# A change to a kernel

A Trainium2 kernel in raw Bass. Each change is traced through the code before it is run; then its result is given, and at the end why.

## The inputs

From the reference program:

~~~python
D_MODEL = 1024
BATCH = 1
SEQ = 256
DEPTH = 2
CTX_LEN = 256
GRID_W = 64
HEAD_DIM = D_MODEL // 16
N_FOURIER_GROUPS = 4
N_NA_HEADS = 4
N_GLA_HEADS = 4
N_GQA_HEADS = 4
N_GQA_KV_HEADS = 2
GQA_GROUP = N_GQA_HEADS // N_GQA_KV_HEADS
GLA_DK = HEAD_DIM // 2
GLA_DV = HEAD_DIM
GLA_GATE_RANK = 16
GLA_TAU = 16.0
GLA_CHUNK = 64
NA_ROWS = 8
NA_COLS = 16
Q_BLOCK = 128
D_FF = 256 * ((8 * D_MODEL // 3 + 255) // 256)
ROPE_THETA = 10000.0
EPS = 1e-6
N_MOD = 9
W_FOURIER = N_FOURIER_GROUPS * HEAD_DIM
W_NA = N_NA_HEADS * HEAD_DIM
W_GLA = N_GLA_HEADS * GLA_DV
W_GQA = N_GQA_HEADS * HEAD_DIM
D_MIX = W_FOURIER + W_NA + W_GLA + W_GQA
D_IN = sum(w for _, w in IN_LAYOUT)
N_META = 16
MIX_WIDTH = D_MODEL
FOX_WIDTH = MIX_WIDTH // 2
RET_WIDTH = MIX_WIDTH - FOX_WIDTH
FOX_HEAD_DIM = 64
FOX_HEADS = FOX_WIDTH // FOX_HEAD_DIM
RET_HEADS = 4
RET_HEAD_DIM = RET_WIDTH // RET_HEADS
D_FF_2 = -(-8 * D_MODEL // (3 * 256)) * 256
BLOCK_Q = 128
RET_CHUNK = 128
def setup_inputs(seed=0):
    out = dict(first_inputs(seed))
    for name, value in second_inputs(seed + 1).items():
        if name != "x":
            out[name + "_2"] = value
    return out
def setup_inputs(seed=0):
    import zlib
    import numpy as np
    out = dict(_drawn_inputs(seed))
    spreads = {}
    factors = {'na_q_norm': 8.0,
     'na_k_norm': 8.0,
     'na_rpb': 8.0,
     'gla_b_gate_f': 7.765,
     'gla_b_gate_b': 7.277,
     'gqa_q_norm': 8.0,
     'gqa_k_norm': 8.0,
     'ret_gn_2': 4.833,
     'ffn_norm_2': 2.835,
     'final_norm_2': 2.667}
    for name, (base, spread) in spreads.items():
        noise = np.random.default_rng([zlib.crc32(name.encode()), seed]).standard_normal(out[name].shape)
        drawn = base * np.exp(spread * noise) if base else spread * noise
        out[name] = jnp.asarray(drawn.astype(out[name].dtype))
    for name, factor in factors.items():
        out[name] = (out[name] * factor).astype(out[name].dtype)
    return out
~~~

## The kernel

This version passes the check below. Parts that the changes do not touch are left out, as marked.

~~~python
import math
from contextlib import ExitStack
import numpy as np
import concourse.bass as bass
import concourse.mybir as mybir
F32 = mybir.dt.float32
F32R = mybir.dt.float32r
I32 = mybir.dt.int32
ALU = mybir.AluOpType
ACT = mybir.ActivationFunctionType
AX = mybir.AxisListType
P = 128
D = 1024
KC = D // P
SEQ = 256
NX, NZ = 256, 256
N1 = NX + NZ
META = 16
# ... lines 19 to 24 left out
HD = 64
RING = 3
MOD_RING = 3
UNIT = 8 * P
# ... lines 29 to 69 left out
C_ONESD, C_SELECT = 0, P
# ... lines 71 to 85 left out
def constants():
# ... lines 87 to 92 left out
    half = np.arange(P) // HD
# ... lines 94 to 96 left out
    for t, at, n in ((c, C_PERM64, HD), (d, C_PERM128, P)):
# ... lines 98 to 111 left out
        at = C_DFTL + t * 2 * SEQ
# ... lines 113 to 154 left out
def build(nc, A, old=None):
    ev = Events(*(old or (None, None)))
    ctx = ExitStack()
    with ctx:
# ... lines 159 to 166 left out
        def sem(name):
            return ctx.enter_context(nc.semaphore(name))
        def made(name, *key, by=1, frees=None, unit=None):
            if name not in ev.sems:
                ev.sems[name] = sem(name)
            ev.count[name] = ev.count.get(name, 0) + by
            ev.table[(name, *key)] = (name, ev.count[name])
            if frees is not None:
                ev.table[("free",) + frees] = (name, ev.count[name])
            if unit is not None:
                ev.table[("unit_used", unit)] = (name, ev.count[name])
            return ev.sems[name], by
        def when(name, *key):
            if ev.counting:
                return high_parts, 1
            family, value = ev.known[(name, *key)]
            if family not in ev.sems:
                ev.sems[family] = sem(family)
            return ev.sems[family], value
        def bank(*key):
            return psum[ev.bank_known.get(key, 0)]
        resid = sb("resid", KC * (META + N1)).rearrange("p (c n) -> p c n", c=KC)
# ... lines 189 to 191 left out
        ring = sb("ring", RING * UNIT).rearrange("p (s n) -> p s n", s=RING)
        high = sb("ring_high", RING * UNIT, F32R)
        low = sb("ring_low", RING * UNIT, F32R)
        high_f = high.bitcast(F32).rearrange("p (s n) -> p s n", s=RING)
        high = high.rearrange("p (s n) -> p s n", s=RING)
        low = low.rearrange("p (s n) -> p s n", s=RING)
# ... lines 198 to 217 left out
        scaled = arena[:, 0:KC * N1].rearrange("p (c n) -> p c n", c=KC)
# ... lines 219 to 239 left out
        sumsq = sb("sumsq", N1)
        rstd = sb("rstd", 2 * N1).rearrange("p (b n) -> p b n", b=2)
# ... lines 242 to 251 left out
        psum = [ctx.enter_context(nc.psum_tensor(f"bank{i}", [P, 512], F32))[:, :] for i in range(8)]
# ... lines 253 to 259 left out
        def cst(at, n=P, rows=P):
            return const[0:rows, at:at + n]
        def cst2(at, n=P, rows=P):
# ... lines 263 to 267 left out
            at = DEPTH * SW1 + l * SW2 + S_L2[name] + j
            return small[0:rows, at:at + 1]
        unit_loaded = [sem(f"unit_loaded{i}") for i in range(RING)]
        high_parts = sem("high_parts")
        low_parts = sem("low_parts")
        BOTH = [(0, 0, NX), (1, NX, N1)]
        ONLY_X = [(0, 0, NX)]
        def after(tag):
            both = [(0, NX, 0, NX), (NX, N1, NX, N1)]
            second = [(0, N2, 0, N2)]
            name, l = tag[0], tag[-1]
# ... lines 279 to 285 stand in the diff
                return [5, 6, 7], both, META, ("ffn2", l), (l, 6)
            if name == "out1":
                return [], [(0, NX, 0, NX)], META, ("ffn2", l), (l, 6)
            if name == "ffn2" and l == 0:
                return [6, 7], both, META, ("ffn1", 1), (1, 0)
            if name == "ffn2":
                return [], [(0, NX, 0, N2)], 0, ("b2", 0), (0, "attn")
            if name == "out2":
                return [], second, 0, ("ffn", l), (l, "ffn")
            return [], second, 0, ("b2", 1) if l == 0 else None, (l + 1, "attn")
# ... lines 296 to 316 left out
        def chunk(v, c):
            return v[c] if isinstance(v, list) else v[:, c]
# ... lines 319 to 322 left out
        def norm_cols(tag, g):
            groups = after(tag)[1]
            return (groups[0][2], groups[-1][3]) if g == "all" else groups[g][2:]
# ... lines 326 to 338 left out
        def first_pairs(l):
# ... lines 340 to 342 left out
            for kind, q, k, c, vcol, at, ready in (
# ... lines 344 to 348 left out
                both = dict(c=c, ready=ready, v_ready=("v_placed", tm, VUNIT1[vcol]), mix=(("out1", l), at))
                out.append(dict(id=(kind + "x", l, c), q=proj1[:, q, 0:NX], k=proj1[:, k, 0:N1],
                                tiles=[(0, P, N1), (P, P, N1)], v=v, kind="na" if kind == "na" else "plain",
                                cols=(0, NX), hi=hi[at][:, 0:NX], lo=lo[at][:, 0:NX], last=l == 1, **both))
                if l == 0:
                    out.append(dict(id=(kind + "z", l, c), q=proj1[:, q, NX:N1], k=proj1[:, k, NX:N1],
                                    tiles=[(0, P, 2 * NZ)], kind="twin", cols=(0, NZ),
                                    v=[(*v[t][0:2], t - 2, 0, NZ) for t in (2, 3)],
                                    hi=hi[at][:, NX:N1], lo=lo[at][:, NX:N1], last=True, **both))
# ... lines 358 to 364 left out
        def fox_pairs(l):
            out = []
            first = META * l
            tiles = [(META, P, META + P), (META + P, P, N2)] if l else [(0, P, P), (P, P, 2 * P), (2 * P, META, N2)]
            spans = ([(P, 0, META, N2), (META, 1, P, P + META), (P, 1, P + META, N2), (META, 2, 2 * P, N2)] if l else
                     [(P, 0, 0, N2), (P, 1, P, N2), (META, 2, 2 * P, N2)])
# ... lines 371 to 406 left out
        block = ctx.enter_context(nc.Block())
        @block.sync
        def _(sp):
            sp.dma_start(c_cols, A["c_cols"].rearrange("p (c s) -> p c s", c=KC)).then_inc(
                *made("c_cols_loaded", 0, by=16))
            sp.dma_start(const[:, 0:C_ONES64], A["consts"][:, 0:C_ONES64]).then_inc(*made("consts_loaded", 0, by=16))
            sp.dma_start(small, A["small"]).then_inc(*made("small_loaded", 0, by=16))
            sp.wait_ge(*when(f"first_mod_loaded{(KC - 1) % FIRST_SLOTS}", KC - 1))
            turns = UNITS // RING
            with sp.Fori(1, turns) as turn:
                for s in range(RING):
                    sp.wait_ge(low_parts, turn * RING + (s + 1 - RING))
                    sp.dma_start(ring[:, s], A["stream"][turn * RING + s]).then_inc(unit_loaded[s], 16)
            for u in range(turns * RING, UNITS):
                sp.wait_ge(low_parts, u - RING + 1)
                sp.dma_start(ring[:, u % RING], A["stream"][u]).then_inc(unit_loaded[u % RING], 16)
            for g in range(2):
                sp.wait_ge(*when("final_norm", (g + 1) * KC // 2 - 1))
                cols = slice(g * KC * NX // 2, (g + 1) * KC * NX // 2)
                sp.dma_start(A["out"][:, cols], xf[:, cols]).then_inc(*made("out_stored", g, by=16))
            sp.wait_ge(*when("out_stored", 1))
        @block.gpsimd
        def _(pool):
            loaded = [2 * KC]
            def mod_loads(upto):
                for n in range(loaded[0], upto):
                    if n >= 2 * KC + MOD_RING:
                        pool.wait_ge(*when("mod_dot", n - MOD_RING))
                    pool.dma_start(mod_ring[:, n % MOD_RING], A["w_mod"][n // (NMOD * KC), n % (NMOD * KC)]).then_inc(
                        *made(f"mod_loaded{n % MOD_RING}", n, by=16))
                loaded[0] = max(loaded[0], upto)
            def norm(tag):
# ... lines 439 to 442 left out
                for g in groups_of(tag):
                    a, b = norm_cols(tag, g)
                    for c in range(1, KC, 2):
                        pool.wait_ge(*when("x_high" if isinstance(how[1], str) else "shifted", to, c, g))
                        pool.tensor_tensor(lo[:, c, a:b], scaled[:, c, a:b], hi[:, c, a:b].bitcast(F32),
# ... lines 448 to 485 left out
                    *made("decayed", l, v))
            def gla_levels(l):
                n = N1 if l == 0 else NX
                pool.wait_ge(*when("gate_sums", l, 1, 1))
                gla_exponents(l, 0, n)
                pool.wait_ge(*when("projected", ("mix1", l), SLOT1[GLAK]))
                pool.wait_ge(*when("projected", ("mix1", l), SLOT1[GLAQ]))
                gla_exponents(l, 1, n)
                for v in range(LEVELS + 1):
                    gla_decayed(l, v, n)
# ... lines 496 to 514 stand in the diff
            def c_loads(l):
                pool.dma_start(csilu[:, 0, :], A["c"].broadcast_to([P, D])).then_inc(*made("c_loaded", l, by=16))
                pool.dma_start(csilu[:, 1, :], A["c_ctx"].broadcast_to([P, D])).then_inc(*made("c_ctx_loaded", l, by=16))
            c_loads(0)
            mod_loads(2 * KC + MOD_RING)
            pool.dma_start(masks, A["masks"].rearrange("p (v n) -> p v n", v=LEVELS)).then_inc(
                *made("masks_loaded", 0, by=16))
            pool.dma_start(wgate[0:32], A["wgate"]).then_inc(*made("wgate_loaded", 0, by=16))
            pool.dma_start(dft, A["dft"]).then_inc(*made("dft_loaded", 0, by=16))
            pool.dma_start(bias, A["na_bias"][0]).then_inc(*made("bias_loaded", 0, by=16))
            for l in range(DEPTH):
                n = N1 if l == 0 else NX
                hidden_low(("ffn1", l), N1, 2, 0 if l == 0 else None)
                norm(("ffn1", l))
# ... lines 529 to 533 left out
                else:
                    pool.dma_start(const2, A["consts2"]).then_inc(*made("consts2_loaded", 0, by=16))
                norm(("out1", l))
                if l == 0:
                    pool.wait_ge(*when("win_max", "nax", 0, 1, 1, 1))
                    pool.dma_start(bias, A["na_bias"][1]).then_inc(*made("bias_loaded", 1, by=16))
# ... lines 540 to 548 left out
        def _(pe):
            taken = [0]
            bank_user = {}
            def take(*key):
                b = taken[0] % 8
                taken[0] += 1
                if b in bank_user:
                    pe.wait_ge(*when("free", *bank_user[b]))
                bank_user[b] = key
                ev.banks[key] = b
                return psum[b]
# ... lines 560 to 566 left out
            def weights():
# ... lines 568 to 570 left out
                return [w[:, u % RING].rearrange("p (b n) -> p b n", b=8) for w in (high, low)]
# ... lines 572 to 575 left out
            def mean_square(tag, g):
                a, b = norm_cols(tag, g)
                pe.wait_ge(*when("sumsq", *sum_key(tag, KC - 1, g)))
                pe.matmul(take("mean", tag, g)[:, 0:b - a], cst(C_ONESD), sumsq[:, a:b], start=True,
                          stop=True).then_inc(*made("mean", tag, g))
            def first_units(tag, keys, n, xh, xl, order, prev=None):
                ps = [take(*key) for key in keys]
                ws = [weights() for key in keys[:2]]
                first = unit[0] - 2
                groups = list(groups_of(prev)) if prev else [None]
                for g in groups:
                    a, b = norm_cols(prev, g) if len(groups) > 1 else (0, n)
                    def part(i, c):
                        mm = product(ps[i][:, a:b], ws[i], c, chunk(xh, c)[:, a:b], chunk(xl, c)[:, a:b],
                                     c == order[0], c == order[-1])
                        if c == order[-1] and g == groups[-1]:
                            mm.then_inc(*made(*keys[i], unit=first + i))
                    for c in order:
                        pe.wait_ge(*when("x_low", tag, c, *([] if g is None else [g])))
                        for i in range(2):
                            part(i, c)
                        if g == 0 and c == 2 and after(prev)[0]:
                            mean_square(prev, 1)
                        if g == 0 and c == 3 and late_scale(prev):
                            mean_square(prev, 0)
                    if len(keys) > 2:
                        if g == groups[0]:
                            ws.append(weights())
                        for c in order:
                            part(2, c)
            def first_modulation(c):
                p = take_at(5 + c % 2, "first_rows", c)
                pe.wait_ge(*when(f"first_mod_loaded{c % FIRST_SLOTS}", c))
                for k in range(KC):
                    r = slice(k % 4 * 32, k % 4 * 32 + 32)
                    mm = pe.matmul(p[r, 0:2 * P], c_wide[:, k], first_mod[:, c % FIRST_SLOTS, k], start=k < 4,
                                   stop=k >= 4)
                mm.then_inc(*made("first_mod", c))
            def first_turn(c):
                p = take_at(7, "first_turned", c)
                pe.wait_ge(*when("first_rows_sb", c))
                for m in range(2):
                    mm = pe.matmul(p[:, 2 * m:2 * m + 2], fresh[:, c % 2, m * P:(m + 1) * P], cst(C_SELECT, 2),
                                   start=True, stop=True)
                mm.then_inc(*made("first_turned", c))
            def start_units(tag, keys, xh, xl):
                ps = [take(*key) for key in keys]
                ws = []
                def part(i, c):
                    if c == 0:
                        ws.append(weights())
                    if i == 0:
                        for g in range(2):
                            pe.wait_ge(*when("x_low", tag, c, g))
# ... lines 630 to 650 stand in the diff
            def late_products(tag, h, nb, w, hi, lo, order):
                late, groups, *_ = after(tag)
                if not late:
                    if not late_scale(tag):
                        mean_square(tag, 0)
                    return
                held = {late[0] * nb // 8: (w, unit[0] - 1)} if late[0] * nb % 8 else {}
                count = 0
                for g, (a, b, _, _) in enumerate(groups):
                    for d in late:
                        p = take("down", tag, h, d, g)
                        for i in range(nb):
# ... lines 663 to 675 left out
                            if count == len(late) * nb + 5:
                                mean_square(tag, 0)
                assert len(held) <= RING
            def ffn(tag, n, parts, prev):
# ... lines 680 to 683 left out
                for h in range(parts):
                    for f in range(nf):
# ... lines 686 to 692 left out
                        for what in ("gate", "up")[h == 0 and f == 1 and begun(prev) > 2:]:
                            p = take(what, tag, h, f)
# ... lines 695 to 700 left out
                    for d in range(first_late(tag) if h == parts - 1 else KC):
                        p = take("down", tag, h, d)
# ... lines 703 to 714 left out
            def project(tag, plan, i, nx, n, src, vtemp, vtiles, prev=None, halfway=None):
# ... lines 716 to 719 left out
                if i >= begun(prev):
                    w = weights()
                    p = take("proj", tag, i)
# ... lines 723 to 727 left out
                if i and plan[i - 1][0] == "V":
                    pe.wait_ge(*when("projected", tag, i - 1))
                    p = take("v_turned", tag, i - 1)
                    for t, (t0, tn) in enumerate(vtiles):
                        mm = pe.transpose(p[0:tn, t * P:(t + 1) * P], src[:, vtemp[i - 1], t0:t0 + tn], cst(C_IDENT))
                    mm.then_inc(*made("v_turned", tag, i - 1))
            def project_out(tag, xh, xl, n, order):
                first_units(tag, [("down", tag, 0, 0), ("down", tag, 0, 1)], n, xh, xl, order)
                for d in range(2, first_late(tag)):
                    w = weights()
                    p = take("down", tag, 0, d)
# ... lines 739 to 742 left out
            def dft_features(l, s):
                s0 = s * NX
                for t in range(2):
                    p = take("dft_d", l, s, t)
# ... lines 747 to 753 left out
            def dft_tokens(l, s):
                p = take("dft_l", l, s)
                pe.wait_ge(*when("dft_ab_dve", l, s))
                pe.wait_ge(*when("dft_ab_act", l, s))
                for g in range(2):
                    n = 0
                    for t in range(2):
                        for part in range(2):
                            at = C_DFTL + (2 * t + part) * SEQ
# ... lines 763 to 968 left out
            def ret_stat(l, what, h):
# ... lines 970 to 975 left out
                pe.matmul(take(what, l, h)[:, 0:N2], cst2(C_ONES128), x, start=True, stop=True).then_inc(
# ... lines 977 to 994 left out
        def _(act):
            split = [0, 0]
            def split_ahead(used):
                split[1] += used
                while split[0] < min(split[1] + RING, UNITS):
                    u = split[0]
                    split[0] += 1
                    if u >= RING:
                        act.wait_ge(*when("unit_used", u - RING))
                    if u < RING:
                        act.wait_ge(*when(f"first_unit_loaded{u}", u))
                    else:
                        act.wait_ge(unit_loaded[u % RING], 16 * (u // RING))
                    act.activation(high[:, u % RING], ring[:, u % RING], ACT.Copy).then_inc(high_parts, 1)
            def ln_exp():
                act.preload_act_table_set(LN_EXP)
            def inverse_root(out, p, n, tag, frees):
                act.activation(out[:, 0:n], p[:, 0:n], ACT.Ln, bias=eps_one[:, 0:1]).then_inc(
                    *made("ln_mean", tag, frees=frees))
                act.wait_ge(*when("ln_mean", tag))
                act.activation(out[:, 0:n], out[:, 0:n], ACT.Exp, scale=-0.5).then_inc(*made("rstd", tag))
            def square(tag, d, g, *ready):
                if ready:
                    act.wait_ge(*when(*ready))
                base = after(tag)[2]
                a, b = norm_cols(tag, g)
                out = sumsq[:, a:b] if d == 0 else squares[:, d % 2, a:b]
                if d >= 3:
                    act.wait_ge(*when("sumsq", *sum_key(tag, d - 2, g)))
                act.activation(out, resid[:, d, base + a:base + b], ACT.Square).then_inc(
                    *made("resid_squares", tag, d, g))
            def root_of_mean(tag, g):
                act.wait_ge(*when("mean", tag, g))
                p = bank("mean", tag, g)
                a, b = norm_cols(tag, g)
                out = row_scale if late_scale(tag) else rstd[:, 0]
                inverse_root(out[:, a:b], p, b - a, (tag, g), ("mean", tag, g))
# ... lines 1032 to 1034 left out
            def norm(tag, g, chunks):
# ... lines 1036 to 1039 left out
                for c in chunks:
                    act.wait_ge(*when("scaled", to, c, g))
                    if isinstance(m, str):
                        act.activation(hi[:, c, a:b], scaled[:, c, a:b], ACT.Copy).then_inc(*made("x_high", to, c, g))
# ... lines 1044 to 1046 left out
                    act.activation(hi[:, c, a:b], scaled[:, c, a:b], ACT.Identity, bias=shift).then_inc(
                        *made("x_high", to, c, g))
                    if c % 2:
                        act.activation(scaled[:, c, a:b], scaled[:, c, a:b], ACT.Identity, bias=shift).then_inc(
                            *made("shifted", to, c, g))
            def early_high(tag, d):
# ... lines 1053 to 1055 left out
                act.activation(hi[:, d, a:b], resid[:, d, base + a:base + b], ACT.Identity, scale=gains(to, how, d)).then_inc(
# ... lines 1057 to 1154 left out
            def head_square(tag, i, ready, x, n):
# ... lines 1156 to 1158 left out
                act.activation(squares[:, i % 2, 0:n], x, ACT.Square).then_inc(*made("head_squares", tag, i))
# ... lines 1160 to 1216 left out
            def mixed_high(pr):
                act.wait_ge(*when("attended", *pr["id"]))
                act.activation(pr["hi"], bank("attended", *pr["id"])[:, pr["cols"][0]:pr["cols"][1]], ACT.Copy).then_inc(
# ... lines 1220 to 1235 left out
            def mixing(l):
# ... lines 1237 to 1239 left out
                for k in range(MIX_STEPS):
# ... lines 1241 to 1255 left out
                    if k == LEVEL_STEP + 2:
                        act.wait_ge(*when("khat", l))
                        p = bank("khat", l)
                        act.activation(khat, p.rearrange("p (t n) -> p t n", t=4), ACT.Copy).then_inc(
                            *made("khat_sb", l, frees=("khat", l)))
                    if k == VUNIT1[GLAV + P] + 3:
                        act.wait_ge(*when("state", l))
                        p = bank("state", l)
# ... lines 1264 to 1267 left out
                    if k == LEVEL_STEP + LEVELS:
                        act.wait_ge(*when("pairs", l, LEVELS, 3))
                        for h in range(4):
                            p = bank("pairs", l, LEVELS, h)
# ... lines 1272 to 1275 left out
                    if k == len(PROJ1) - 2:
                        split_ahead(1)
# ... lines 1278 to 1282 left out
                    if k == len(PROJ1):
                        for s in range(2 - l):
                            act.wait_ge(*when("dft_d", l, s, 1))
                            act.activation(dft_ab[:, s, 1], bank("dft_d", l, s, 1), ACT.Copy).then_inc(
                                *made("dft_ab_act", l, s, frees=("dft_d", l, s, 1)))
                    if k == len(PROJ1) + 1:
                        hi, _ = x_parts(N1)
                        for s in range(2 - l):
                            act.wait_ge(*when("dft_l", l, s))
                            act.activation(hi[:, 0:2, s * NX:(s + 1) * NX],
                                           bank("dft_l", l, s).rearrange("p (g n) -> p g n", g=2), ACT.Copy).then_inc(
# ... lines 1294 to 1309 left out
            def second_mixing(l):
                tp = ("b2", l)
                tiles = fox_tiles(l)
                for k in range(FOX_STEPS):
# ... lines 1314 to 1317 left out
                    for h in ret_at(k - 5):
                        act.wait_ge(*when("ret_out", l, h))
                        p = bank("ret_out", l, h)
# ... lines 1321 to 1341 left out
            def ret_square(l, h):
# ... lines 1343 to 1345 left out
                act.activation(squares[:, h % 2, 0:N2], proj2[:, RQ + h, :], ACT.Square).then_inc(
                    *made("ret_squares", l, h))
            def ret_root(l, h):
                act.wait_ge(*when("ret_var", l, h))
                p = bank("ret_var", l, h)
                if h >= 2:
                    act.wait_ge(*when("ret_normed", l, h - 2))
                inverse_root(rstd[:, h % 2], p, N2, ("ret", l, h), ("ret_var", l, h))
            def first_rows(c):
                act.wait_ge(*when("first_mod", c))
                if c >= 2:
                    act.wait_ge(*when("first_turned", c - 2))
                act.activation(fresh[:, c % 2, 0:2 * P], bank("first_rows", c)[:, 0:2 * P], ACT.Copy).then_inc(
                    *made("first_rows_sb", c, frees=("first_rows", c)))
            def first_high(c):
                to = ("ffn1", 0)
                hi, _ = parts_for(to)
                act.wait_ge(*when("mod_first", c, 0))
                for g in range(2):
                    a, b = norm_cols(("start",), g)
                    act.wait_ge(*when("scaled", to, c, g))
                    act.activation(hi[:, c, a:b], scaled[:, c, a:b], ACT.Identity, bias=mod[:, 0, g, c:c + 1]).then_inc(
                        *made("x_high", to, c, g))
            act.wait_ge(*when("c_cols_loaded", 0))
            act.wait_ge(*when("c_wide_cleared"))
# ... lines 1371 to 1390 stand in the diff
                act.activation(csilu[:, s], csilu[:, s], ACT.Silu).then_inc(*made("c_silu", 0, s))
            for l in range(DEPTH):
                t1, tm, to, t2 = ("ffn1", l), ("mix1", l), ("out1", l), ("ffn2", l)
                n = N1 if l == 0 else NX
                ffn(t1, N1, 2)
                mixing(l)
                for i in range(2):
                    head_square(("gla", l), i, when("gla_out_sb", l, 1 - l, i), proj1[:, GLAQ + i, 0:n], n)
                for i in range(2):
                    head_root(("gla", l), i, n)
                for c in (4, 5):
                    high_part(to, x_parts(N1), c, n, proj1[:, GLAQ + c - 4, 0:n], when("mix_gla", l, c - 4))
                for d in range(first_late(to)):
                    if d < KC - 1:
                        split_ahead(1)
                    square(to, d, "all", "resid", to, 0, d)
# ... lines 1407 to 1412 left out
            for l in range(DEPTH):
# ... lines 1414 to 1416 left out
                for d in range(first_late(to)):
                    if d < KC - 1:
                        split_ahead(1)
                    square(to, d, "all", "resid", to, 0, d)
# ... lines 1421 to 1425 left out
        def _(dve):
            split = [0, 0]
            def split_ahead(used):
                split[1] += used
                while split[0] < min(split[1] + RING, UNITS):
                    u = split[0]
                    split[0] += 1
                    dve.wait_ge(high_parts, u + 1)
                    dve.tensor_tensor(low[:, u % RING], ring[:, u % RING], high_f[:, u % RING],
                                      ALU.subtract).then_inc(low_parts, 1)
            def mod_dot(l, j):
# ... lines 1437 to 1439 left out
                for s in range(streams):
# ... lines 1441 to 1444 left out
                    dve.tensor_tensor_reduce(junk[:, s], mod_ring[:, n % MOD_RING], csilu[:, s], 1.0, 0.0,
                                             ALU.mult, ALU.add, mod_raw[:, l, s, j:j + 1]).then_inc(*made(*dots[s]))
# ... lines 1447 to 1449 left out
            def mod_finish(l, m, streams):
                cols = slice(m * KC, (m + 1) * KC)
# ... lines 1452 to 1454 left out
                add = 1.0 if m in (1, 4, 7) else 0.0
                dve.scalar_tensor_tensor(mod[:, l, 0:streams, cols], mod_raw[:, l, 0:streams, cols], add, b,
                                         ALU.add, ALU.add).then_inc(*made("mod_sum", l, m))
                dve.wait_ge(*when("mod_sum", l, m))
                half = 0.5 if m in (2, 8) else 1.0
                dve.tensor_scalar(mod[:, l, 0:streams, cols], mod[:, l, 0:streams, cols], half, None,
                                  ALU.mult).then_inc(*made("mod", l, m))
            def sum_squares(tag, d, g):
                a, b = norm_cols(tag, g)
                dve.wait_ge(*when("resid_squares", tag, d, g))
                if d == 0:
                    return
                if d >= 2:
                    dve.wait_ge(*when("sumsq", *sum_key(tag, d - 1, g)))
                dve.tensor_tensor(sumsq[:, a:b], sumsq[:, a:b], squares[:, d % 2, a:b], ALU.add).then_inc(
                    *made("sumsq", tag, d, g))
                if g == "all" and d == KC - 1:
                    for k in range(2):
                        ev.table[("sumsq", tag, d, k)] = ev.table[("sumsq", tag, d, g)]
# ... lines 1474 to 1478 left out
            def norm(tag, g, chunks):
                _, _, base, to, (l, m) = after(tag)
                hi, lo = parts_for(to)
                a, b = norm_cols(tag, g)
# ... lines 1483 to 1486 left out
                dve.wait_ge(*when("rstd", (tag, g)))
                for c in chunks:
                    scale = scalar2(l, m, c) if gain else mod[:, l, s, (m + 1) * KC + c:(m + 1) * KC + c + 1]
                    dve.scalar_tensor_tensor(scaled[:, c, a:b], resid[:, c, base + a:base + b], scale,
                                             rstd[:, 0, a:b], ALU.mult, ALU.mult).then_inc(*made("scaled", to, c, g))
                    if c % 2:
# ... lines 1493 to 1495 left out
                        if gain:
                            last = dve.tensor_tensor(lo[:, e, a:b], scaled[:, e, a:b], high_e, ALU.subtract)
                        else:
                            last = dve.scalar_tensor_tensor(lo[:, e, a:b], scaled[:, e, a:b],
                                                            mod[:, l, s, m * KC + e:m * KC + e + 1], high_e,
                                                            ALU.add, ALU.subtract)
                        last.then_inc(*made("x_low_dve", to, e, g))
                        ev.table[("x_low", to, e, g)] = ev.table[("x_low_dve", to, e, g)]
            def ffn(tag, n, parts, l=None, before=None):
                nf = FC // parts
                late = tag in SCALED_LATE
                for f in range(parts * nf):
                    h, g = f // nf, f % nf
                    if late:
                        dve.wait_ge(*when("gate", tag, h, g))
                        p = bank("gate", tag, h, g)
                        if g == 0:
                            dve.wait_ge(*when("rstd", (before, 0)))
# ... lines 1514 to 1563 left out
            def residual(tag, l, m, streams, h, nb, last_part, dots_of=None):
# ... lines 1565 to 1570 left out
                def add(d, parts, *g):
# ... lines 1572 to 1582 left out
                    last.then_inc(*made("resid", tag, h, d, *g, frees=("down", tag, h, d, *g)))
# ... lines 1584 to 1626 left out
            def project(tag, plan, i, n, src, vtemp):
# ... lines 1628 to 1639 left out
                if not on_act(tag, i):
# ... lines 1641 to 1644 left out
                    if tag[0] == "b2":
# ... lines 1646 to 1648 left out
                        if i == 0:
                            dve.wait_ge(*when("rstd", (("ffn", 0) if tag[1] else ("ffn2", 1), 0)))
# ... lines 1651 to 1660 left out
            def head_norm(tag, i, x, gain, n, *ready):
                dve.wait_ge(*when("rstd", (tag, i)))
                dve.wait_ge(*when(*ready))
                dve.scalar_tensor_tensor(x, x, gain, rstd[:, i % 2, 0:n], ALU.mult, ALU.mult).then_inc(
# ... lines 1665 to 1669 left out
            def rope_sin(tag, i, sin, n):
# ... lines 1671 to 1673 left out
                dve.tensor_tensor(fresh[:, 0, 0:n], bank("rotated", tag, i)[:, 0:n], sin, ALU.mult).then_inc(
                    *made("rope_sin", tag, i, frees=("rotated", tag, i)))
            def rope(tag, i, x, cos, n, *ready):
# ... lines 1677 to 1679 left out
                dve.tensor_tensor(x, fresh[:, 0, 0:n], fresh[:, 1, 0:n], ALU.add).then_inc(*made("roped", tag, i))
            def maxima(pr, j):
# ... lines 1682 to 1686 left out
                for e in range(2):
# ... lines 1688 to 1692 left out
                    if pr["kind"] == "na":
                        dve.wait_ge(*when("bias_loaded", pr["id"][1]))
                        at = (2 * pr["c"] + e) * 6 * 64 + (2 - 2 * j) * 64
                        dve.tensor_tensor_reduce(out[:, 0:NX], p[:, 0:NX], bias[:, at:at + NX], 1.0, -3e38,
                                                 ALU.add, ALU.max, st[:, 0:1]).then_inc(*made("win_max", *key, e))
                        dve.tensor_reduce(st[:, 1:2], p[:, NX:N1], AX.X, ALU.max).then_inc(
                            *made("ctx_max", *key, e))
                    elif pr["kind"] == "fox":
                        dve.tensor_tensor_reduce(out[:, 0:nk], p[0:nq, 0:nk], cst2(C_CAUSAL + 2 * P - q0, nk, nq),
                                                 1.0, -3e38, ALU.add, ALU.max, st[:, 0:1]).then_inc(
# ... lines 1703 to 1722 left out
            def normalise(pr, j):
# ... lines 1724 to 1726 left out
                for e in range(2):
# ... lines 1728 to 1730 left out
                    if pr["kind"] == "na":
                        dve.tensor_tensor(st[:, 6:7], st[:, 4:5], st[:, 5:6], ALU.add).then_inc(
# ... lines 1733 to 1752 left out
            def gla_log_gates(l):
                for g in range(2):
# ... lines 1755 to 1757 left out
                    dve.tensor_scalar(y, p, scalar1(l, "bf" if g == 0 else "bb"), None, ALU.add).then_inc(
# ... lines 1759 to 1761 left out
            def gla_sums(l):
                for g in range(2):
# ... lines 1764 to 1767 left out
                    for s in range(2):
# ... lines 1769 to 1774 left out
                        dve.tensor_tensor_scan(o, eps_one[:, 1:2].broadcast_to([P, NX]), i, 0.0, ALU.mult,
                                               ALU.add).then_inc(*made("gate_sums", l, g, s))
# ... lines 1777 to 1793 left out
            def mixing(l):
# ... lines 1795 to 1798 left out
                for k in range(MIX_STEPS):
# ... lines 1800 to 1839 left out
                    if 0 <= s < 2 - l:
                        for c in range(2):
                            dve.wait_ge(*when("gla_out", l, s, c))
                            dve.tensor_copy(proj1[:, GLAQ + c, s * NX:(s + 1) * NX],
                                            bank("gla_out", l, s, c)[:, 0:NX]).then_inc(
                                                *made("gla_out_sb", l, s, c, frees=("gla_out", l, s, c)))
                    if k == len(PROJ1):
                        for s in range(2 - l):
                            dve.wait_ge(*when("dft_d", l, s, 0))
                            dve.tensor_copy(dft_ab[:, s, 0], bank("dft_d", l, s, 0)).then_inc(
                                *made("dft_ab_dve", l, s, frees=("dft_d", l, s, 0)))
                    if k == len(PROJ1) + 1:
                        hi, lo = x_parts(N1)
                        for s in range(2 - l):
                            at = slice(s * NX, (s + 1) * NX)
                            dve.wait_ge(*when("four_high", l, s))
                            dve.tensor_tensor(lo[:, 0:2, at], bank("dft_l", l, s).rearrange("p (g n) -> p g n", g=2),
# ... lines 1857 to 1867 left out
            def ret_low(l, h):
                n = N2 if l == 0 else NX
                to, at = ("out2", l), slice(N2 - n, N2)
# ... lines 1871 to 1874 left out
            def ret_norm(l, h):
                dve.wait_ge(*when("rstd", ("ret", l, h)))
                x = proj2[:, RQ + h, :]
                dve.scalar_tensor_tensor(x, x, scalar2(l, "gn", h), rstd[:, h % 2, 0:N2], ALU.mult,
                                         ALU.mult).then_inc(*made("ret_normed", l, h))
            def ret_decay(l, h):
                dve.wait_ge(*when("ret_pairs", l, h))
                p = bank("ret_pairs", l, h)
# ... lines 1883 to 1891 left out
            def ret_centre(l, h):
                dve.wait_ge(*when("ret_mean", l, h))
                p = bank("ret_mean", l, h)
                dve.tensor_tensor(proj2[:, RQ + h, :], proj2[:, RQ + h, :], p[:, 0:N2], ALU.subtract).then_inc(
                    *made("ret_centred", l, h, frees=("ret_mean", l, h)))
            def forget_gates(l, k):
                tp = ("b2", l)
                y, e = negc[0:8, 0, :], negc[0:8, 1, :]
                if k == 2:
                    dve.wait_ge(*when("projected", tp, 0))
                    dve.tensor_scalar(y, y, scalar2(l, "bfg", 0, 8), None, ALU.add).then_inc(*made("flog_y", l))
# ... lines 1903 to 1957 left out
            def first_shift_scale(c):
                dve.wait_ge(*when("first_turned", c))
                p = bank("first_turned", c)
                for m in range(2):
                    last = dve.tensor_scalar(mod[:, 0, :, m * KC + c], p[:, 2 * m:2 * m + 2], scalar1(0, "bmod", m * KC + c),
                                             float(m), ALU.add, ALU.add)
                    if m == 0:
                        last.then_inc(*made("mod_first", c, m))
                    else:
                        last.then_inc(*made("mod_first", c, m, frees=("first_turned", c)))
            def first_scaled(c):
# ... lines 1969 to 1975 stand in the diff
            def first_low(c):
                to = ("ffn1", 0)
                hi, lo = parts_for(to)
                for g in range(2):
                    a, b = norm_cols(("start",), g)
                    dve.wait_ge(*when("x_high", to, c, g))
                    dve.scalar_tensor_tensor(lo[:, c, a:b], scaled[:, c, a:b], mod[:, 0, g, c:c + 1],
                                             hi[:, c, a:b].bitcast(F32), ALU.add, ALU.subtract).then_inc(
# ... lines 1984 to 2007 stand in the diff
                    dve.tensor_scalar(scalar1(l, name), scalar1(l, name), HD ** -0.5, None, ALU.mult).then_inc(
                        *made("gain_scaled", l, name))
            dve.wait_ge(*when("gain_scaled", DEPTH - 1, "gqaq"))
            for l in range(DEPTH):
                t1, tm, to, t2 = ("ffn1", l), ("mix1", l), ("out1", l), ("ffn2", l)
                n = N1 if l == 0 else NX
                streams = BOTH if l == 0 else ONLY_X
                for h in ffn(t1, N1, 2, 0 if l == 0 else None):
                    residual(t1, l, 2, BOTH, h, FC // 2, h == 1, 0 if l == 0 else None)
                mixing(l)
                for c in range(2):
# ... lines 2019 to 2034 left out
            dve.wait_ge(*when("rstd", (("ffn", 1), 0)))
            for c in range(KC):
                dve.scalar_tensor_tensor(xf[:, c * NX:(c + 1) * NX], resid[:, c, META:META + NX],
                                         small[:, S_FINAL + c:S_FINAL + c + 1], rstd[:, 0, 0:NX],
# ... lines 2039 to 2055 left out
def swap_heads(w, at, axis):
    idx = np.arange(w.shape[axis])
    idx[at:at + 4 * HD] = at + np.concatenate([np.arange(HD) + HD * h for h in (0, 2, 1, 3)])
    return np.take(w, idx, axis)
def columns(v):
    return v.reshape(-1, P).T
def kernel(**inputs):
# ... lines 2063 to 2071 left out
    for l in range(DEPTH):
        units += ffn_units(a["ffn1_w1"][l], a["ffn1_w3"][l], a["ffn1_w2"][l], 2)
        w = swap_heads(a["w_in"][l], off[names.index("gqaq")], 1)
        for name, part in order:
            i = names.index(name)
            units.append(blocks(w[:, off[i]:off[i + 1]])[part:part + 1])
# ... lines 2078 to 2110 left out
    for half in range(2):
        for j in range(6):
            rows = a["na_rpb"][:, :, j - 2 - half + 7]
            got = rows[:, :, col]
            na_bias[:, half, :, :, j] = np.where(inside[None, None], got, np.float32(NEG)).transpose(0, 2, 1, 3)
# ... lines 2116 to 2118 left out
    arrays = {
        "stream": np.concatenate(units, 0),
# ... lines 2121 to 2130 left out
    def program(old):
        nc = bacc.Bacc("TRN2", target_bir_lowering=False, num_devices=1)
        A = {k: nc.dram_tensor(f"{k}_dram", v.shape, mybir.dt.from_np(v.dtype), kind="ExternalInput").ap()
             for k, v in arrays.items()}
        A["out"] = nc.dram_tensor("out_dram", (P, KC * NX), F32, kind="ExternalOutput").ap()
# ... lines 2136 to 2141 left out
~~~

## The check

Each version is built for the chip and then run in the instruction-level simulator with its race detector on. The run must end, and the outputs must be finite and agree with the reference within bounds. A version can fail by a data race, a semaphore race, a deadlock, NaN or inf, wrong values, a read of memory that it has not written, or a refusal by the build. The simulator fills memory that was never written with NaN and refuses most reads of bytes that still belong to an earlier tile. The race detector takes semaphore waits and drains, with what follows from them, as order. Queue order serves between TensorE's matmuls and transposes, except in the row-tile case below; on another engine it does not order a compute instruction's write after an earlier compute instruction's read, whatever the distance. It also counts as data races, when nothing orders them, two engines on one PSUM bank and 32-partition quadrant, reads included; two matmuls from different row tiles of one tiling mode into one bank and quadrant; and two Pool instructions in which different Q7 cores both read or both write the same 16 partitions, the cores being counted from each operand's start partition. A wait on an engine's compute instruction covers its earlier compute instructions. Most reads of SBUF or PSUM bytes last written under another tensor's name are refused, padding included.

## Change 1, to the kernel above

~~~diff
--- before.py
+++ after.py
@@ -279,7 +279,7 @@
             if name in ("out2", "ffn") and l == 1:
                 return [], [(0, NX, 0, NX)], META, ("ffn", 1) if name == "out2" else None, (l, "ffn")
             if name == "start":
-                return list(range(KC)), both, META, ("ffn1", 0), (0, 0)
+                return [], both, META, ("ffn1", 0), (0, 0)
             if name == "ffn1":
                 return [6, 7], both, META, ("mix1", l), (l, 3)
             if name == "out1" and l == 0:
@@ -496,19 +496,19 @@
                     if 1 <= v < LEVELS:
                         gla_exponents(l, v + 1, n)
             half = KC // 2
+            for i in range(2):
+                pool.dma_start(resid[:, i * half:(i + 1) * half, META:META + NX], A["x"][:, i * half:(i + 1) * half]).then_inc(
+                    *made(f"x_loaded{i}", i, by=16))
+            for i in range(2):
+                pool.dma_start(resid[:, i * half:(i + 1) * half, META + NX:META + N1],
+                               A["ctx"][:, i * half:(i + 1) * half]).then_inc(*made(f"ctx_loaded{i}", i, by=16))
             for c in range(KC):
-                if c < 2:
-                    at = META + c * NX
-                    for i in range(2):
-                        pool.dma_start(resid[:, i * half:(i + 1) * half, at:at + NX],
-                                       A["ctx" if c else "x"][:, i * half:(i + 1) * half]).then_inc(
-                                           *made(f"ctx_loaded{i}" if c else f"x_loaded{i}", i, by=16))
-                for s in ((), (), (0, 1), (2,))[c] if c < 4 else ():
-                    pool.dma_start(ring[:, s], A["stream"][s]).then_inc(*made(f"first_unit_loaded{s}", s, by=16))
                 if c >= FIRST_SLOTS:
                     pool.wait_ge(*when("first_mod", c - FIRST_SLOTS))
                 pool.dma_start(first_mod[:, c % FIRST_SLOTS], A["w_mod_first"][c].rearrange("p (k n) -> p k n", k=KC)).then_inc(
                     *made(f"first_mod_loaded{c % FIRST_SLOTS}", c, by=16))
+                for s in ((0, 1), (), (2,))[c] if c < 3 else ():
+                    pool.dma_start(ring[:, s], A["stream"][s]).then_inc(*made(f"first_unit_loaded{s}", s, by=16))
             pool.dma_start(resid[:, :, 0:META], A["meta"]).then_inc(*made("meta_loaded", 0, by=16))
             pool.dma_start(const[:, C_ONES64:CONSTS], A["consts"][:, C_ONES64:CONSTS]).then_inc(
                 *made("consts_loaded_rest", 0, by=16))
@@ -630,21 +630,25 @@
                     mm = product(ps[i], ws[i], c, xh[:, c], xl[:, c], c == 0, c == KC - 1)
                     if c == KC - 1:
                         mm.then_inc(*made(*keys[i], unit=i))
+                means = take("mean", ("start",))
+                pe.wait_ge(*when("consts_loaded", 0))
+                pe.wait_ge(*when("first_sums", 0))
+                pe.matmul(means[:, 0:NX], cst(C_ONESD), sumsq[:, 0:NX], start=True, stop=True)
                 pe.wait_ge(*when("c_cols_silu", 0))
-                for c in range(KC):
+                first_modulation(0)
+                first_turn(0)
+                pe.wait_ge(*when("first_sums", 1))
+                pe.matmul(means[:, NX:N1], cst(C_ONESD), sumsq[:, NX:N1], start=True, stop=True).then_inc(
+                    *made("mean", ("start",)))
+                for c in range(1, KC):
                     first_modulation(c)
-                    if c == 0:
-                        pe.wait_ge(*when("consts_loaded", 0))
-                    if c < 2:
-                        mean_square(("start",), c)
-                    if c >= 4:
-                        part(2, c - 4)
+                    if c >= 3:
+                        part(2, c - 3)
                     first_turn(c)
-                    if c >= 2:
-                        part(0, c - 2)
-                        part(1, c - 2)
+                    part(0, c - 1)
+                    part(1, c - 1)
                 pe.wait_ge(*when("consts_loaded_rest", 0))
-                for i, c in ((0, 6), (1, 6), (2, 4), (2, 5), (0, 7), (1, 7), (2, 6), (2, 7)):
+                for i, c in ((2, 5), (0, 7), (1, 7), (2, 6), (2, 7)):
                     part(i, c)
             def begun(prev):
                 return 3 if len(groups_of(prev)) > 1 else 2
@@ -1371,20 +1375,24 @@
             act.activation(c_wide[:, :, 0:2], c_cols, ACT.Silu).then_inc(*made("c_cols_silu", 0))
             ln_exp()
             act.wait_ge(*when("eps_one", 1))
+            half = KC // 2
             for g in range(2):
-                for d in range(KC):
-                    square(("start",), d, g, f"ctx_loaded{d // 4}" if g else f"x_loaded{d // 4}", d // 4)
-                first_rows(g)
-                root_of_mean(("start",), g)
+                a, b = norm_cols(("start",), g)
+                for i in range(2):
+                    act.wait_ge(*when(f"ctx_loaded{i}" if g else f"x_loaded{i}", i))
+                    c = slice(i * half, (i + 1) * half)
+                    act.activation(scaled[:, c, a:b], resid[:, c, META + a:META + b], ACT.Square).then_inc(
+                        *made("first_squares", g, i))
+            first_rows(0)
+            split_ahead(1 - RING)
+            act.wait_ge(*when("mean", ("start",)))
+            inverse_root(rstd[:, 0], bank("mean", ("start",)), N1, ("start",), ("mean", ("start",)))
             first_high(0)
-            split_ahead(1 - RING)
             split_ahead(1)
-            first_high(1)
-            first_rows(2)
-            split_ahead(1)
-            first_high(2)
-            for c in range(3, KC):
+            for c in range(1, KC):
                 first_rows(c)
+                if c == 3:
+                    split_ahead(1)
                 first_high(c)
             for s in range(2):
                 act.wait_ge(*when("c_ctx_loaded" if s else "c_loaded", 0))
@@ -1969,7 +1977,7 @@
                 dve.wait_ge(*when("mod_first", c, 1))
                 for g in range(2):
                     a, b = norm_cols(("start",), g)
-                    dve.wait_ge(*when("rstd", (("start",), g)))
+                    dve.wait_ge(*when("rstd", ("start",)))
                     dve.scalar_tensor_tensor(scaled[:, c, a:b], resid[:, c, META + a:META + b],
                                              mod[:, 0, g, KC + c:KC + c + 1], rstd[:, 0, a:b], ALU.mult,
                                              ALU.mult).then_inc(*made("scaled", ("ffn1", 0), c, g))
@@ -1984,24 +1992,27 @@
                                                  *made("x_low_dve", to, c, g))
                     ev.table[("x_low", to, c, g)] = ev.table[("x_low_dve", to, c, g)]
             for g in range(2):
-                for d in range(KC):
-                    sum_squares(("start",), d, g)
-                if g == 0:
-                    dve.wait_ge(*when("small_loaded", 0))
-                first_shift_scale(g)
+                a, b = norm_cols(("start",), g)
+                dve.wait_ge(*when("first_squares", g, 1))
+                dve.tensor_tensor(scaled[:, 0:4, a:b], scaled[:, 0:4, a:b], scaled[:, 4:8, a:b], ALU.add).then_inc(
+                    *made("first_fours", g))
+                dve.wait_ge(*when("first_fours", g))
+                dve.tensor_tensor(scaled[:, 0:2, a:b], scaled[:, 0:2, a:b], scaled[:, 2:4, a:b], ALU.add).then_inc(
+                    *made("first_twos", g))
+                dve.wait_ge(*when("first_twos", g))
+                dve.tensor_tensor(sumsq[:, a:b], scaled[:, 0, a:b], scaled[:, 1, a:b], ALU.add).then_inc(
+                    *made("first_sums", g))
+            dve.wait_ge(*when("small_loaded", 0))
+            first_shift_scale(0)
+            split_ahead(1 - RING)
             first_scaled(0)
             first_low(0)
-            split_ahead(1 - RING)
-            first_scaled(1)
             split_ahead(1)
-            first_low(1)
-            first_shift_scale(2)
-            first_scaled(2)
-            split_ahead(1)
-            first_low(2)
-            for c in range(3, KC):
+            for c in range(1, KC):
                 first_shift_scale(c)
                 first_scaled(c)
+                if c == 3:
+                    split_ahead(1)
                 first_low(c)
             for l in range(DEPTH):
                 for name in ("naq", "gqaq"):
~~~

### Trace

**Step 1. Hunks in order.**
- `after`: the late list of `("start",)` goes from `list(range(KC))` to `[]`.
- Pool: the four `resid` loads move ahead of the `first_mod` loads. The `ring` loads of units 0 and 1 follow the c=0 load, and unit 2 follows the c=2 load.
- PE `start_units`: one bank, `means`, receives two matmuls. `part` calls come one c earlier, and the tail list shrinks.
- ACT: squares go into `scaled` in four wide instructions. One `inverse_root` covers 512 columns, and the third `split_ahead` moves to c==3.
- DVE `first_scaled`: waits on `("rstd", ("start",))`.
- DVE start: a tree sum in `scaled` into `sumsq`, with new order for `first_shift_scale` and the splits; the third split moves to c==3.

**Step 2. The empty late list.** `begun(prev)` uses `groups_of(prev)`, whose body is left out. If it counts the groups of `after`, `both` still gives two and `begun` stays 3, matching three started units. If it went by the late list, it would change. The printed lines do not decide this, so no finding rests on it.

**Step 3. Pool loads.** At c=0 there is no wait, so `first_unit_loaded0` and `first_unit_loaded1` follow the first load. Unit 2 is issued after the c=2 load, which at worst waits on an earlier `first_mod`. PE reaches `first_mod` 0, 1 and 2 without unit 2, because `part(2, 0)` first occurs at c=3. Each `first_unit_loaded` semaphore keeps one increment of 16. Unit 2 can arrive.

**Step 4. The squares and the tree.** Do the in-place sums race? ACT writes `scaled[:, 0:4]` and `scaled[:, 4:8]` for each g. DVE waits for `first_squares", g, 1`, which covers i=0. The adds are then separated by waits on `first_fours` and `first_twos`. `first_scaled(0)` later overwrites `scaled[:, 0]`, which the adds read. It waits on `rstd`, ACT made that after `mean`, and PE issued the second mean matmul after `first_sums` 1. That chain covers every add, so the overwrite is ordered. Operands are SBUF fp32, [128, 4, 256] at the widest, all starting at partition 0. Whether other names share these arena columns is in lines left out.

**Step 5. The mean bank.** Three keys take banks 0 to 2, so `means` is bank 3, apart from 5, 6 and 7 of `take_at`. The two matmuls write columns 0:256 and 256:512, filling 2 KiB exactly. Both have `start=True`. The Trainium skill's PSUM page says such a matmul clears the bits of the whole bank but leaves data it does not write, and nothing accumulates here afterwards. ACT reads after the single `mean` increment on the second matmul, which covers the first. The names `("mean", ("start",))` and `("rstd", ("start",))` agree among `take`, `bank`, `made`, `frees` and both waits.

**Step 6. First trips, c=0 to 2.** Can the three engines always move?
- PE does `first_modulation(0)`, then `first_turn(0)` waits on `first_rows_sb` 0. ACT reaches `first_rows(0)` after squares that need only loads. PE then completes the mean.
- ACT splits unit 0 (`split[1]` = -2, limit 1), makes `rstd`, then waits in `first_high(0)` for DVE's scaled chunk 0.
- DVE does `first_shift_scale(0)`, splits unit 0 (`high_parts` ≥ 1 is met), scales chunk 0, does `first_low(0)`, then splits unit 1 (`high_parts` ≥ 2, which ACT supplies after `first_high(0)`). `low_parts` reaches 2.
- PE at c=1: modulation, turn, then `part(0, 0)` and `part(1, 0)` with units 0 and 1. DVE's `first_shift_scale(1)` is fed by `first_turn(1)`, issued before those parts.
- c=2 uses the same order, with chunk 1. It moves on.

**Step 7. The c=3 trip.** PE's new order is `first_modulation(c)`, `if c >= 3: part(2, c - 3)`, `first_turn(c)`. At c=3 that is `part(2, 0)` ahead of `first_turn(3)`. In `part`, `if c == 0: ws.append(weights())` takes the third unit, u=2. It returns views of `high` and `low` in slot 2.

Who writes `low[:, 2]`? Only DVE's `split_ahead`, with `low_parts` as its increment. Its calls give `split[1]` = -2, -1 and 0, with limits 1, 2 and 3. The third call, which handles u=2, now stands at `if c == 3:` after `first_shift_scale(3)` and `first_scaled(3)`.

`first_shift_scale(3)` begins with `dve.wait_ge(*when("first_turned", c))`, c=3. That increment is on the last matmul of PE's `first_turn(3)`, which sits behind `part(2, 0)` in the PE program.

**Step 8. Is the cycle real?** The wait lines in `weights` and `product` are left out (568 to 575). But `part(2, 0)` multiplies by the low half of unit 2, so it must follow `low_parts` = 3. A wait in either helper comes before `first_turn(3)`. The cycle would be:
- PE: `part(2, 0)` waits for `low_parts` ≥ 3.
- DVE: it holds `low_parts` at 2 while waiting for `first_turned` 3.
- PE: `first_turned` 3 is behind `part(2, 0)`.

Might ACT help? ACT does `first_rows(3)` once `first_mod` 3 has come, then splits the high half of unit 2, then blocks in `first_high(3)` on `mod_first` 3, also from DVE. It does not raise `low_parts`.

Could LDWEIGHTS pull-ahead free PE? The skill's TensorE page keeps MATMULs in program order, and a blocked wait stops what follows. In the old code unit 2 was split on DVE beside chunk 2, while `part(2, 0)` came at c=4, so the cycle was absent.

**Step 9. Remaining places.** The parts cover each pair once: for i=0 and 1, chunks 0 to 6 in the loop and 7 in the tail; for i=2, chunks 0 to 4 in the loop and 5, 6, 7 in the tail. On SP, `first_mod_loaded` for c=7 also never comes if PE stops early enough, so SP waits too and cannot break the cycle.

**Step 10. Weighing.** The only certain fault is the cycle at c=3 between PE's `part(2, 0)` and DVE's `first_shift_scale(3)`. It does not depend on timing, since both sides are in program order. The tree sum and the shared mean bank look ordered. The unseen wait is the only soft point; without it the low half would be read unordered. The forecast is that the run stops with PE, DVE and ACT waiting on one another.

Verdict before the run: it deadlocks (chance of passing: 4 in 100).

### Result

The version deadlocked.

~~~text
DeadlockException: Deadlock detected!
simulate(): machine quiescent with 14 timeline(s) still parked — deadlock:
  Core 0: DVE waits for PE, PE waits for DVE.
  The program has branches, so an instruction said to be still to come may never run.
  Core 0: DVE is stuck at I-21144 (TensorScalarPtr, kernel.py:1970): first_turned (Sem150) is 3 and must be >= 4. PE I-946 (Matmult, kernel.py:618) would add 1, but comes 5 instructions after I-940, where PE is stuck; 4 more instructions would add to it.
  Core 0: PE is stuck at I-940 (Matmult, kernel.py:573): low_parts (Sem104) is 2 and must be >= 3. DVE I-21152 (TensorTensor, kernel.py:1442) would add 1, but comes 5 instructions after I-21144, where DVE is stuck; 521 more instructions would add to it.
  Core 0: SP is stuck at I-26342 (FusedRegOps, just before kernel.py:419): low_parts (Sem104) is 2 and must be >= 3. DVE I-21152 (
~~~

## Trying a fix

Steps 7 and 8 found this fault. DVE needs first_turned at 4, the c=3 turn, but it is 3. PE, stuck in part(2, 0), needs low_parts at 3, but it is 2. Splitting unit 2 before first_shift_scale(3) breaks the cycle and keeps the new PE order. SP's line is cut off.

~~~diff
--- before.py
+++ after.py
@@ -2010,8 +2010,8 @@
             split_ahead(1)
             for c in range(1, KC):
+                if c == 3:
+                    split_ahead(1)
                 first_shift_scale(c)
                 first_scaled(c)
-                if c == 3:
-                    split_ahead(1)
                 first_low(c)
             for l in range(DEPTH):
~~~

DVE's split now needs only high_parts at 3. ACT supplies that after first_rows(3), which waits for first_mod 3, and PE issues that modulation before part(2, 0). Hence low_parts can reach 3 and first_turn(3) can follow. The number and order of splits stay the same. Left-out uses of the empty late list, and arena names overlapping the wide squares in scaled, could still hide a second fault, but a pass is likelier. Chance of passing: 82 in 100.

The patched version passed the check.

The run confirms that the two-line move on DVE cures the deadlock. By the diff it adds no wait. It does not settle a chip's behaviour, since the patched version was not run on one. Given up is scaling chunk 3 before that split. Issuing `first_turn(c)` before `part(2, c - 3)` on PE is another place, untested.

## Why change 1 failed

An in-order queue does not pass a blocked wait, so a count that a consumer needs must not stand behind a wait for something that the consumer issues later. This comes from the code and the message. Before the change the third split came before `first_low(2)`, and `part(2, 0)` first came at c=4. A chip would hang too, since the same semaphore waits stand in its instruction streams; not run.

The trace in hindsight. The forecast of a deadlock was right, though step 10 counts ACT among the engines waiting on one another, and the message closes the cycle with DVE and PE alone. Steps 7 and 8 decided it.

Step 9 is false on which wait holds SP: "On SP, `first_mod_loaded` for c=7 also never comes if PE stops early enough, so SP waits too". The message has SP parked on `low_parts`, and that wait in the SP program follows the `first_mod_loaded` wait, so SP had passed it.

Step 8 rested on the left-out wait in `weights` or `product`; the message settles that doubt by showing PE stuck on `low_parts` at a matmul. Step 2 on `begun` and step 4 on arena sharing also rested on left-out lines; the patched version passed with both as the change has them.

To carry over. When a change moves the work that makes a value later, or its use earlier, check that on the producing engine this work precedes every wait that can be met only after the consumer has used the value, whether the consumer makes the awaited increment itself or another engine makes it after waiting for the consumer.
